# A change to a kernel

A Trainium2 kernel in Tile. Each change is traced through the code before it is run; then its result is given, and at the end why.

## The inputs

From the reference program:

~~~python
D_MODEL = 1024
BATCH = 1
SEQ = 1024
DEPTH = 2
CTX_LEN = 256
GRID_W = 64
N_EVEN = (DEPTH + 1) // 2
N_ODD = DEPTH // 2
NORM_EPS = 1e-6
F32 = jnp.float32
LRU_WIDTH = D_MODEL
LRU_HEADS = 8
LRU_HEAD_DIM = LRU_WIDTH // LRU_HEADS
LRU_CONV = 4
LRU_C = 8.0
S5_WIDTH = D_MODEL // 2
S5_GROUP = 16
S5_GROUPS = S5_WIDTH // S5_GROUP
S5_STATE = 64
S5_DT_MIN = 1e-3
S5_DT_MAX = 1e-1
EVEN_SPLITS = (LRU_WIDTH, 2 * LRU_WIDTH, 2 * LRU_WIDTH + S5_WIDTH)
EVEN_IN = 2 * LRU_WIDTH + 2 * S5_WIDTH
EVEN_MIX = LRU_WIDTH + S5_WIDTH
MLA_HEADS = 8
MLA_Q_RANK = 384
MLA_KV_RANK = 256
MLA_NOPE = 128
MLA_ROPE = 64
MLA_V = 128
MLA_WIDTH = MLA_HEADS * MLA_V
MLA_SPLITS = (MLA_Q_RANK, MLA_Q_RANK + MLA_KV_RANK, MLA_Q_RANK + MLA_KV_RANK + MLA_ROPE)
MLA_IN = MLA_Q_RANK + MLA_KV_RANK + MLA_ROPE + MLA_WIDTH
MLA_SCALE = 1.0 / math.sqrt(MLA_NOPE + MLA_ROPE)
ROPE_AXIS = MLA_ROPE // 2
ROPE_BASE = 10000.0
Q_BLOCK = 128
kernel_name = 'hybrid_rglru_s5_mla_prefix_dit'
~~~

The reference program's inputs, by name, type and shape:

~~~text
x: float32 [1, 1024, 1024]
c: float32 [1, 1024]
ctx: float32 [1, 256, 1024]
c_ctx: float32 [1024]
norm_g: float32 [2, 1024]
mod_w: float32 [2, 1024, 3072]
mod_b: float32 [2, 3072]
ev_w_in: float32 [1, 1024, 3072]
lru_conv_w: float32 [1, 4, 1024]
lru_conv_b: float32 [1, 1024]
lru_wr: float32 [1, 2, 8, 128, 128]
lru_br: float32 [1, 2, 1024]
lru_wi: float32 [1, 2, 8, 128, 128]
lru_bi: float32 [1, 2, 1024]
lru_lam: float32 [1, 2, 1024]
s5_lam_re: float32 [1, 2, 32, 64]
s5_lam_im: float32 [1, 2, 32, 64]
s5_log_dt: float32 [1, 2, 32, 64]
s5_b_re: float32 [1, 2, 32, 64, 16]
s5_b_im: float32 [1, 2, 32, 64, 16]
s5_c_re: float32 [1, 2, 32, 16, 64]
s5_c_im: float32 [1, 2, 32, 16, 64]
s5_d: float32 [1, 32, 16]
s5_glu_w: float32 [1, 512, 512]
s5_glu_b: float32 [1, 512]
ev_w_out: float32 [1, 1536, 1024]
mla_w_in: float32 [1, 1024, 1728]
mla_q_norm: float32 [1, 384]
mla_w_uq: float32 [1, 384, 1536]
mla_kv_norm: float32 [1, 256]
mla_w_ukv: float32 [1, 256, 2048]
mla_w_out: float32 [1, 1024, 1024]
final_g: float32 [1024]
~~~

## The kernel

This version passes the check below. Parts that the changes do not touch are left out, as marked.

~~~python
import math
from contextlib import ExitStack
import numpy as np
import concourse.bass as bass
import concourse.tile as tile
from concourse import mybir
F32 = mybir.dt.float32
F32R = mybir.dt.float32r
AF = mybir.ActivationFunctionType
ALU = mybir.AluOpType
PSUM = bass.MemoryType.PSUM
DRAM = bass.MemoryType.DRAM
NCTX, NLAT, NT = 256, 1024, 1280
BLK = ((0, 256), (256, 512), (768, 512))
SEG = ((0, 256, 1), (256, 1024, 0))
CH, NCH = 8, 160
EXT = NCH + 32
MAGIC = 1.5 * 2.0 ** 23
TWO_PI = float(np.float32(6.283185))
ONE_PI = TWO_PI / 2
INV_2PI = 1.0 / (2.0 * math.pi)
C1 = 6.28125
C2 = float(np.float32(np.round((2 * math.pi - C1) * 2 ** 21) / 2 ** 21))
C3 = 2 * math.pi - C1 - C2
EPS = 1e-6
SCALE = 1.0 / math.sqrt(192.0)
def shape_constants():
    ident = np.eye(128, dtype=np.float32)
    d = np.repeat(np.arange(2), 64)[:, None]
    j = 7 - np.arange(8)[None, :]
# ... lines 31 to 39 left out
    dmask[:, 0] = np.eye(16)
    inv = np.float32(10000.0) ** (-np.arange(0, 32, 2, dtype=np.float32) / np.float32(32))
    t = np.arange(NLAT)
    row = (t // 64).astype(np.float32)[:, None] * inv
    col = (t % 64).astype(np.float32)[:, None] * inv
    cosr, sinr = [], []
    for a in (row, col):
        cosr += [np.cos(a).T, np.cos(a).T]
        sinr += [-np.sin(a).T, np.sin(a).T]
    cosr, sinr = np.concatenate(cosr, 0), np.concatenate(sinr, 0)
    rope = np.stack([np.concatenate([cosr, cosr], 0), np.concatenate([sinr, sinr], 0)], 1)
    return {
        "ident": ident, "sel": np.tile(np.eye(32, 2, dtype=np.float32), (4, 1)), "kpow": kpow, "tau": tau,
        "dmask": dmask.reshape(128, 16), "rope": rope.astype(np.float32),
    }
N1_ORDER = (6, 0, 1, 2, 3, 4, 5, 7)
ROPE_ORDER = np.concatenate([np.arange(0, 16), np.arange(32, 48), np.arange(16, 32), np.arange(48, 64)])
def lay_out(x, c, ctx, c_ctx, norm_g, mod_w, mod_b, ev_w_in, lru_conv_w, lru_conv_b, lru_wr, lru_br,
            lru_wi, lru_bi, lru_lam, s5_lam_re, s5_lam_im, s5_log_dt, s5_b_re, s5_b_im, s5_c_re, s5_c_im,
            s5_d, s5_glu_w, s5_glu_b, ev_w_out, mla_w_in, mla_q_norm, mla_w_uq, mla_kv_norm, mla_w_ukv,
            mla_w_out, final_g):
    def chan(a):
        return a.reshape(*a.shape[:-1], -1, 128)
    def wtiles(w, n=128):
        k, m = w.shape
        return w.reshape(k // 128, 128, m // n, n).transpose(2, 1, 0, 3)
    def states(a):
        return a[0].transpose(0, 2, 1).reshape(128, 32)
    out = {}
    out["xT"] = np.concatenate([ctx[0], x[0]], 0).T.reshape(8, 128, NT)
    out["cT"] = np.stack([c[0], c_ctx], 0).reshape(2, 8, 128).transpose(2, 1, 0)
    out["mod_w"] = mod_w
    out["mod_b"] = mod_b.reshape(2, 3, 8, 128).transpose(3, 0, 1, 2)
    out["gains"] = np.concatenate([
        norm_g.reshape(2, 8, 128).transpose(2, 0, 1).reshape(128, 16), final_g.reshape(8, 128).T,
        mla_q_norm[0].reshape(3, 128).T, mla_kv_norm[0].reshape(2, 128).T,
        s5_glu_b[0].reshape(4, 128).T], 1)
    out["w_in"] = wtiles(ev_w_in[0])
    out["lru"] = np.concatenate([
        lru_conv_w[0].reshape(4, 8, 128).transpose(2, 1, 0),
        lru_conv_b[0].reshape(8, 128).T[:, :, None],
        lru_lam[0].reshape(2, 8, 128).transpose(2, 1, 0),
        np.stack([lru_br[0], lru_bi[0]], 1).reshape(4, 8, 128).transpose(2, 1, 0)], 2)
    out["gate_w"] = np.stack([lru_wr[0], lru_wi[0]], 1).reshape(4, 8, 128, 128).transpose(1, 2, 0, 3)
    out["s5p"] = np.stack([states(s5_lam_re), states(s5_lam_im), states(s5_log_dt)], 1)
    out["s5bc"] = np.stack(
        [a[0].transpose(0, 2, 1, 3).reshape(128, 32, 16) for a in (s5_b_re, s5_b_im)]
        + [a[0].transpose(0, 3, 1, 2).reshape(128, 32, 16) for a in (s5_c_re, s5_c_im)], 1)
    dd = s5_d[0].reshape(8, 4, 16).transpose(1, 2, 0)
    out["s5d"] = np.stack([dd, dd], 1).reshape(128, 8)
    out["glu_w"] = wtiles(s5_glu_w[0])
    out["w_out"] = wtiles(ev_w_out[0])
    wi = mla_w_in[0]
    kr = wi[:, 640:704][:, ROPE_ORDER]
    out["mla_in"] = wtiles(np.concatenate([kr, kr, wi[:, 384:640], wi[:, :384], wi[:, 704:]], 1))
    uq = mla_w_uq[0].reshape(384, 8, 192)
    out["w_uq"] = wtiles(np.concatenate(
        [uq[:, :, :128].reshape(384, 1024), uq[:, :, 128:][:, :, ROPE_ORDER].reshape(384, 512)], 1))
    ukv = mla_w_ukv[0].reshape(256, 8, 256)
    out["w_uk"] = wtiles(ukv[:, :, :128].reshape(256, 1024))
    out["w_uv"] = wtiles(ukv[:, :, 128:].reshape(256, 1024), 256)
    out["w_o"] = wtiles(mla_w_out[0])
    out.update(shape_constants())
    return {k: np.ascontiguousarray(v) for k, v in out.items()}
class Kernel:
    def __init__(self, ctx, tc, t):
        self.tc, self.nc, self.t = tc, tc.nc, t
        self.const = ctx.enter_context(tc.tile_pool(name="const", bufs=1))
        self.dram = ctx.enter_context(tc.tile_pool(name="dram", bufs=1, space=DRAM))
        self.n = 0
        self.last = self.extra = None
        self.vk = "s5"
    def pool(self, name, side="left"):
        return self.tc.alloc_tile_pool(name=name, bufs=1, side=side, reuse_waits="tile")
    def tl(self, pool, shape, tag, bufs, dtype=F32):
        self.n += 1
        return pool.tile(shape, dtype, name=f"{tag}_{self.n}", tag=tag, bufs=bufs)
    def big(self, shape=(128, NT), dtype=F32, name="b"):
        self.n += 1
        return self.slots.tile(list(shape), dtype, name=f"{name}_{self.n}", tag="big", bufs=11)
    def far(self, shape=(128, NT), dtype=F32, name="f"):
        self.n += 1
        return self.rslots.tile(list(shape), dtype, name=f"{name}_{self.n}", tag="far", bufs=16)
    def more(self, shape=(128, NT), dtype=F32, name="m"):
        if self.extra is None:
            return self.big(shape, dtype, name)
        self.n += 1
        return self.extra.tile(list(shape), dtype, name=f"{name}_{self.n}", tag="more", bufs=7)
    def qslot(self, shape, dtype=F32, name="q"):
        self.n += 1
        return self.rslots.tile(list(shape), dtype, name=f"{name}_{self.n}", tag="q", bufs=9)
    def bslot(self, shape=(128, NT), dtype=F32, name="s"):
        self.n += 1
        return self.bp.tile(list(shape), dtype, name=f"{name}_{self.n}", tag="b", bufs=8)
    def bank(self, shape, tag, bufs):
        n = math.prod(shape[1:])
        p = self.tl(self.ps, [128, 512], tag, bufs)[:, 0:n]
        if len(shape) == 2:
            return p
        names = "abc"[:len(shape) - 1]
        return p.rearrange(f"p ({' '.join(names)}) -> p {' '.join(names)}", **dict(zip(names, shape[1:])))
    def split(self, raw, pool, tag, bufs, shape):
        nc = self.nc
        self.n += 1
        hi = pool.tile(shape, F32R, name=f"{tag}_hi_{self.n}", tag=tag + "h", bufs=bufs)
        nc.scalar.copy(hi, raw)
        lo = pool.tile(shape, F32R, name=f"{tag}_lo_{self.n}", tag=tag + "l", bufs=bufs)
        nc.vector.tensor_sub(lo, raw, hi.bitcast(F32))
        return hi, lo
    def weights(self, src, k, n=128):
        nc = self.nc
        self.n += 1
        raw = self.wp.tile([128, k, n], F32, name=f"wraw_{self.n}", tag="wraw", bufs=1)
        nc.sync.dma_start(raw, src)
        return self.split(raw, self.wp, "w", 2, [128, k, n])
    def mm3(self, out, w, x, start, stop):
        mm = self.nc.tensor.matmul
        mm(out, w[0], x[0], start=start, stop=False)
        mm(out, w[0], x[1], start=False, stop=False)
        mm(out, w[1], x[0], start=False, stop=stop)
    def table(self, *a, **k):
        if self.last is None:
            self.last = self.nc.scalar.activation(*a, **k)
        else:
            with self.tc.issue_after(self.last.ins):
                self.last = self.nc.scalar.activation(*a, **k)
    def load_const(self):
        nc, t = self.nc, self.t
        def ld(name):
            a = self.const.tile(list(t[name].shape), F32, name=f"c_{name}", tag=f"c_{name}")
            nc.sync.dma_start(a, t[name])
            return a
        self.cT = ld("cT")
# ... lines 173 to 178 left out
        self.ones = c.tile([128, 128], F32, name="ones")
        nc.vector.memset(self.ones, 1.0)
        self.eps = c.tile([128, 1], F32, name="eps")
        nc.vector.memset(self.eps, EPS)
        self.half_pi = c.tile([128, 1], F32, name="half_pi")
        nc.vector.memset(self.half_pi, math.pi / 2)
        self.cs = c.tile([128, 8, 32], F32, name="cs")
        nc.vector.memset(self.cs, 0.0)
        nc.scalar.activation(self.cs[:, :, 0:2], self.cT, AF.Silu)
        self.gneg = c.tile([128, 29], F32, name="gneg")
        nc.vector.tensor_scalar(self.gneg, self.gains[:, 0:29], -1.0, None, ALU.mult)
        self.mod = {}
        for layer, part in ((0, 0), (0, 1), (0, 2), (1, 0), (1, 1), (1, 2)):
            self.mod[layer, part] = c.tile([128, 2, 8], F32, name=f"mod{layer}{part}")
    def mod_load(self, runs, alloc):
        nc, t = self.nc, self.t
        tiles = []
        for j in range(4):
            m = alloc([128, 2, 512], name="mw")
            c0 = 0
            for layer, part, k0, nk in runs:
                a = part * 1024 + 128 * k0
                nc.sync.dma_start(m[:, :, c0:c0 + 128 * nk],
                                  t["mod_w"][layer, 256 * j:256 * j + 256, a:a + 128 * nk].rearrange("(a p) c -> p a c", a=2))
                c0 += 128 * nk
            tiles.append(m)
        return tiles
    def mod_unit(self, runs, tiles, alloc, tag="s5", bufs=2):
        nc = self.nc
        pm = self.bank([128, 512], tag, bufs)
        for kt in range(8):
            g = 32 * (kt % 4)
            nc.tensor.matmul(pm[g:g + 32, :], self.cs[:, kt, :], tiles[kt // 2][:, kt % 2], start=(kt < 4), stop=(kt >= 4))
        row = alloc([128, 512], name="mrow")
        nc.vector.tensor_copy(row, pm)
        pt = self.bank([128, 4, 2], tag, bufs)
        for cc in range(4):
            nc.tensor.matmul(pt[:, cc], row[:, 128 * cc:128 * cc + 128], self.sel, start=True, stop=True)
        c0 = 0
        for layer, part, k0, nk in runs:
            for i in range(2):
                nc.vector.tensor_add(self.mod[layer, part][:, i, k0:k0 + nk], pt[:, c0:c0 + nk, i],
                                     self.mod_b[:, layer, part, k0:k0 + nk])
            c0 += nk
    def norm_scale(self, layer, k0, nk):
        sc = self.mod[layer, 1]
        g = self.gneg[:, 8 * layer + k0:8 * layer + k0 + nk]
        for i in range(2):
            self.nc.vector.scalar_tensor_tensor(sc[:, i, k0:k0 + nk], sc[:, i, k0:k0 + nk], 1.0, g, ALU.add, ALU.mult)
    def neg_rstd(self, banks, r, n):
        nc = self.nc
        for ps, s, z in banks:
            nc.scalar.activation(r[:, s:s + z], ps, AF.Ln, bias=self.eps, scale=1.0 / n)
        for ps, s, z in banks:
            e = r[:, s:s + z]
            t = self.row((128, z))
            nc.scalar.activation(e, e, AF.Exp, scale=-0.5)
            nc.scalar.activation(t, e, AF.Square, scale=math.sqrt(0.5 / n))
            nc.vector.scalar_tensor_tensor(t, ps, n * EPS, t, ALU.add, ALU.mult)
            nc.vector.scalar_tensor_tensor(e, t, -1.5, e, ALU.add, ALU.mult)
        return r
    def column_sums(self, acc, n=NT, tag="g", bufs=3):
        blocks = BLK if n == NT else [(s, min(512, n - s)) for s in range(0, n, 512)]
        banks = []
        for s, z in blocks:
            p = self.bank([128, z], tag, bufs)
            self.nc.tensor.matmul(p, self.ones, acc[:, s:s + z], start=True, stop=True)
            banks.append((p, s, z))
        return banks
    def s5_small(self):
        nc, t, c, sp = self.nc, self.t, self.const, self.sp
        tt, ts, stt = nc.vector.tensor_tensor, nc.vector.tensor_scalar, nc.vector.scalar_tensor_tensor
        LR, LI, LD = self.s5p[:, 0], self.s5p[:, 1], self.s5p[:, 2]
        sm = sp.tile([128, 12, 32], F32, name="s5small")
        dt, lr, th, n_, u, den, nr, fr, fi, x1, x2 = (sm[:, i] for i in range(11))
        self.s5_rho = c.tile([128, 32], F32, name="s5rho")
        self.s5_u8 = c.tile([128, 32], F32, name="s5u8")
# ... lines 256 to 264 left out
        NP = 19
        v = sp.tile([128, 32, NP], F32, name="s5v", tag="vx", bufs=4)
        w = sp.tile([128, 32, NP], F32, name="s5w", tag="vx", bufs=4)
        bc = lambda a, k: a.unsqueeze(2).to_broadcast([128, 32, k])
        kpow = sp.tile([128, 2, NP], F32, name="s5k")
# ... lines 270 to 275 left out
        sn = sp.tile([128, 32, NP], F32, name="s5sin")
        hs = sp.tile([128, 32, NP], F32, name="s5half")
# ... lines 278 to 301 left out
        ccp = sp.tile([128, 2, 32, 16], F32, name="s5c")
        nc.sync.dma_start(ccp, t["s5bc"][:, 2:4])
        bb = sp.tile([128, 2, 33, 16], F32, name="s5bb")
# ... lines 305 to 316 left out
    def s5_weights(self, Pre, Pim, bb, ccp):
        nc, sp = self.nc, self.sp
        tt, stt = nc.vector.tensor_tensor, nc.vector.scalar_tensor_tensor
        scr = self.s5scr = self.dram.tile([16, 128, 4, 2, 128], F32, name="s5scr")
        seq = self.s5seq = self.dram.tile([32, 16, 256], F32, name="s5seq")
        Kt = sp.tile([128, 8, 144], F32, name="s5K")
# ... lines 323 to 325 left out
        for Q in range(8):
# ... lines 327 to 364 left out
            for g4 in range(4):
                g = 4 * Q + g4
                o = pk[32 * g4:32 * g4 + 32]
                for k in range(2):
                    C = Cs[k][:, g4].rearrange("p m h -> p (m h)")
# ... lines 370 to 385 left out
        for kt in range(8):
# ... lines 387 to 393 left out
        for kt in range(1, 8):
# ... lines 395 to 415 left out
    def row(self, shape=(128, 512), name="row"):
        return self.tl(self.rp, list(shape), "row", 2)
    def w_in(self, nts, evacs):
        ws = [self.weights(self.t["w_in"][nt], 8) for nt in nts]
        ps = [[self.bank([128, z], tag, 3) for _, z in BLK] for tag, _ in zip(("mm", "g"), nts)]
        def part(w, p, b, kt):
            s, z = BLK[b]
            self.mm3(p[b], (w[0][:, kt], w[1][:, kt]), tuple(a[:, s:s + z] for a in self.n0[kt]), kt == 0, kt == 7)
# ... lines 424 to 432 left out
        for evac, p in zip(evacs, ps):
            for b, (s, z) in enumerate(BLK):
                evac(p[b], s, z)
    def chunks_in(self, nts, outs):
        nc = self.nc
        evacs, tiles = [], []
        for _ in nts:
            o = self.big([128, CH, NCH], name="chunks")
            def evac(p, s, z, o=o):
                nc.scalar.copy(o[:, ::-1, s // CH:(s + z) // CH], p.rearrange("p (c j) -> p j c", j=CH))
            evacs.append(evac)
            tiles.append(o)
        self.w_in(nts, evacs)
        for o, d in zip(tiles, outs):
            nc.gpsimd.dma_start(d, o)
    def fill(self, n=1):
        for _ in range(n):
            if self.fillers:
                self.raw_in(*self.fillers.pop(0))
    def raw_in(self, nt, out):
        nc = self.nc
        self.w_in((nt,), (self.raw_evac(out),))
    def raw_evac(self, out):
        def evac(p, s, z):
            o = self.row((128, z))
            self.nc.scalar.copy(o, p)
            self.nc.sync.dma_start(out[:, s:s + z], o)
        return evac
    def lru_prep(self):
# ... lines 462 to 479 left out
        self.lru_s = self.const.tile([128, 2, 8, 2], F32, name="lrus")
# ... lines 481 to 487 left out
        def evac(p, s, z):
            nc.scalar.copy(x[:, s:s + z], p)
            nc.scalar.activation(u[:, s:s + z], p, AF.Identity, bias=cw(4), scale=cw(2))
        self.w_in((h,), (evac,))
        stt = nc.vector.scalar_tensor_tensor
        for s, z, _ in SEG:
# ... lines 494 to 497 left out
    def head_mix(self, h, u, us):
# ... lines 499 to 537 left out
        nc.gpsimd.dma_start(self.mixdr[h], hs[0])
    def s5t(self, shape, tag, bufs=1):
        return self.tl(self.sp, shape, tag, bufs)
    def s5_tables(self, b):
# ... lines 542 to 556 left out
    def s5_batch(self, b, cos, sn):
# ... lines 558 to 564 left out
        U = self.s5t([128, 2, NCH], "U", 2)
# ... lines 566 to 570 left out
        H = self.s5t([128, 4 * EXT + 2], "H")
# ... lines 572 to 587 left out
        Hv = H[:, 1:1 + 4 * EXT].rearrange("p (k g c) -> p k g c", k=2, g=2)
        nc.gpsimd.memset(Hv[0:64, :, :, 0:1], 0.0)
        nc.gpsimd.memset(Hv[64:128, :, :, EXT - 1:EXT], 0.0)
        nc.gpsimd.tensor_copy(Hv[64:128, :, :, 0:32], Hv[64:128, :, :, NCH:EXT])
        Hn = Hv[:, :, :, 0:NCH]
        tt(t2, sn[:, ::-1], Hn[:, ::-1], ALU.mult)
        R = S
# ... lines 595 to 597 left out
        for g in range(2):
            nc.tensor.matmul(p[:, g], w[:, 4, g], U[:, g], start=True, stop=False)
            nc.tensor.matmul(p[:, g], w[:, 2, g], R[:, 0, g], start=False, stop=False)
            nc.tensor.matmul(p[:, g], w[:, 3, g], R[:, 1, g], start=False, stop=True)
        y = self.s5t([128, 2, NCH], "y")
        nc.scalar.copy(y, p)
        for g in range(2):
            c0 = (2 * b + g) * 16
            nc.sync.dma_start(self.ydr[c0:c0 + 16].rearrange("h j c -> j h c"), y[:, g])
    def s5_act(self):
        nc = self.nc
        self.ys = ys = []
        for i in range(4):
            y = self.big(name="yg")
            nc.sync.dma_start(y, self.ydr[128 * i:128 * i + 128].rearrange("p j c -> p (j c)"))
            nc.scalar.activation(y, y, AF.Gelu_apprx_tanh)
            ys.append((y, *self.split_big(y, alloc=self.bslot if i < 3 else self.big)))
    def s5_glu(self):
        nc = self.nc
        by_chunk = lambda a: a.rearrange("p (c j) -> p j c", j=CH)
        ys, gbs = self.ys, []
        for i in range(4):
            gb = self.big(name="gb")
            nc.sync.dma_start(gb, self.gbdr[128 * i:128 * i + 128])
            nc.scalar.activation(gb, gb, AF.Silu)
            gbs.append(by_chunk(gb))
        for i in range(4):
            w = self.weights(self.t["glu_w"][i], 4)
            g = self.big(name="glu")
            for s, z in BLK:
                p = self.bank([128, z], "g", 3)
                for kt in range(4):
                    self.mm3(p, (w[0][:, kt], w[1][:, kt]), (ys[kt][1][:, s:s + z], ys[kt][2][:, s:s + z]), kt == 0, kt == 3)
                nc.scalar.activation(g[:, s:s + z], p, AF.Sigmoid, bias=self.gains[:, 29 + i:30 + i])
            nc.vector.tensor_mul(g, g, ys[i][0])
            nc.vector.tensor_mul(gbs[i], g.rearrange("p (j c) -> p j c", j=CH), gbs[i])
            self.mix[8 + i] = self.split_big(gbs[i].rearrange("p j c -> p c j").rearrange("p c j -> p (c j)"), alloc=self.bslot if i < 3 else self.big)
    def mix_a(self, h):
        nc = self.nc
        m, g = self.big(name="mixa"), self.big(name="ga")
        nc.sync.dma_start(m, self.mixdr[h])
        nc.sync.dma_start(g, self.gadr[h])
        nc.scalar.activation(g, g, AF.Silu)
        nc.vector.tensor_mul(m, m, g)
        self.mix[h] = self.split_big(m, alloc=self.far)
    def split_big(self, m, width=NT, alloc=None):
        nc, alloc = self.nc, alloc or self.big
        hi = alloc([128, width], F32R, name="hi")
        nc.scalar.copy(hi, m)
        lo = alloc([128, width], F32R, name="lo")
        nc.vector.tensor_sub(lo, m, hi.bitcast(F32))
        return hi, lo
    def layer0(self):
        nc, tc = self.nc, self.tc
        dr = lambda name, shape: self.dram.tile(shape, F32, name=name)
        self.udr, self.ydr = (dr(n, [512, CH, NCH]) for n in ("udr", "ydr"))
        self.gbdr = dr("gbdr", [512, NT])
        self.mixdr, self.gadr, self.x1dr = (dr(n, [8, 128, NT]) for n in ("mixdr", "gadr", "x1dr"))
        self.rp = self.pool("rows")
        self.slots = self.pool("L")
        self.wp = self.pool("wp", "right")
        self.rslots = self.pool("n0", "right")
        self.norm0()
        self.gp = self.pool("gw")
        self.sp = self.pool("setup")
        urows = lambda d, i: d[128 * i:128 * i + 128]
        gbs = [(20 + i, urows(self.gbdr, i)) for i in range(4)]
# ... lines 665 to 672 left out
        for h in range(8):
# ... lines 674 to 679 left out
            if h < 3:
                for _ in range(2 if h else 4):
                    next(step)
            if h == 2:
                self.sp.release()
                self.sp = self.pool("sp")
                self.chunks_in((18, 19), [urows(self.udr, i) for i in (2, 3)])
                tabs = [self.s5_tables(b) for b in range(2)]
            if h > 2:
                for b in range(3 * h - 9, 3 * h - 6):
                    self.s5_batch(b, *tabs[b])
                    if b < 14:
                        tabs.append(self.s5_tables(b + 2))
                self.fill()
        self.fill()
        self.s5_batch(15, *tabs[15])
        self.sp.release()
        self.gp.release()
        self.bp = self.pool("B")
        self.s5_act()
        self.fill(len(self.fillers) - 2)
        last = [self.fillers.pop(0) for _ in range(2)]
        evs = [self.raw_evac(o) for _, o in last]
        self.w_in([nt for nt, _ in last], evs)
        for h in range(8):
            self.mix_a(h)
        self.s5_glu()
        self.out0()
    def out0(self):
        nc = self.nc
        runs = [((1, part, 4 * u, 4),) for part in (1, 0, 2) for u in range(2)]
        gt = self.mod[0, 2]
        acc = self.bslot([128, NT], name="acc1")
        for dt in range(8):
            ws = [self.weights(self.t["w_out"][dt, :, 6 * i:6 * i + 6], 6) for i in range(2)]
            xr = self.big([128, NT], name="xr")
            nc.sync.dma_start(xr, self.t["xT"][dt])
            ps = [self.bank([128, z], "g" if dt % 2 else "mm", 3) for _, z in BLK]
            for n, w in enumerate(ws):
                for p, (s, z) in zip(ps, BLK):
                    for k in range(6):
                        x = self.mix[6 * n + k]
                        self.mm3(p, (w[0][:, k], w[1][:, k]), tuple(a[:, s:s + z] for a in x), n + k == 0, n * k == 5)
            for p, (s, z), i in zip(ps, BLK, (1, 0, 0)):
                nc.vector.scalar_tensor_tensor(xr[:, s:s + z], p, gt[:, i, dt:dt + 1], xr[:, s:s + z], ALU.mult, ALU.add)
            if dt < 7:
                nc.gpsimd.dma_start(self.x1dr[dt], xr)
            else:
                nc.gpsimd.dma_start(self.x1dr[dt], xr)
                self.x17 = xr
            if dt == 0:
                nc.scalar.activation(acc, xr, AF.Square)
            else:
                sq = self.big([128, NT], name="sq1")
                nc.scalar.activation(sq, xr, AF.Square)
                nc.vector.tensor_add(acc, acc, sq)
            if dt < 6:
                self.mod_unit(runs[dt], self.mod_load(runs[dt], self.big), self.row)
        self.norm_scale(1, 0, 8)
        self.sums1 = self.column_sums(acc)
    def norm1(self):
        nc = self.nc
        self.n1 = {}
        sh = self.mod[1, 0][:, ::-1]
        for dt in N1_ORDER:
            al = self.far if dt < 6 else self.big
            hi = al([128, NT + 2], F32R, name="n1hi")
            lo = al([128, NT + 2], F32R, name="n1lo")
            if dt == 7:
                x = self.x17
            else:
                x = self.big(name="n1x")
                nc.sync.dma_start(x, self.x1dr[dt])
            nc.scalar.copy(hi[:, 256:258], sh[:, :, dt])
            nc.vector.tensor_sub(lo[:, 256:258], sh[:, :, dt], hi.bitcast(F32)[:, 256:258])
            for s, z, i in ((0, 256, 1), (258, NLAT, 0)):
                e = slice(s, s + z)
                xs = x[:, 0:256] if i else x[:, 256:]
                sc = self.mod[1, 1][:, i, dt:dt + 1]
                nc.scalar.activation(hi[:, e], xs, AF.Copy, scale=sc)
                nc.vector.scalar_tensor_tensor(lo[:, e], xs, sc, hi.bitcast(F32)[:, e], ALU.mult, ALU.subtract)
            self.n1[dt] = hi, lo
    def proj1(self, nt, lat, spread=False, alloc=None):
        nc = self.nc
        w = self.weights(self.t["mla_in"][nt], 8)
        n = NLAT if lat else NT
        o = (alloc or self.big)([128, n], name="pr")
        bias = self.wp.tile([128, 2], F32, name=f"bias{nt}", tag="bias", bufs=4)
        off = NCTX if lat else 0
        if lat:
            blocks = [(256 + 342 * i, 342) for i in range(3)]
        else:
            blocks = [(0, 258), (258, 512), (770, 512)]
        ps = [self.bank([128, z], "mm", 3) for _, z in blocks]
        if spread:
            order = [(b, kt) for kt in N1_ORDER for b in range(3)]
        else:
            order = [(b, kt) for b in range(3) for kt in N1_ORDER]
        for b, kt in order:
            s, z = blocks[b]
            self.mm3(ps[b], (w[0][:, kt], w[1][:, kt]), tuple(a[:, s:s + z] for a in self.n1[kt]),
                     kt == N1_ORDER[0], kt == N1_ORDER[-1])
        for p, (s, z) in zip(ps, blocks):
            if s <= 256 < s + z:
                nc.vector.tensor_copy(bias, p[:, 256 - s:258 - s])
            for a, b in ((s, min(s + z, 256)), (max(s, 258), s + z)):
                if a < b:
                    t0 = a - (2 if a >= 258 else 0)
                    nc.vector.tensor_mul(o[:, t0 - off:t0 - off + b - a], p[:, a - s:b - s], self.rstd1[:, t0:t0 + b - a])
        return o, bias
    def low_rank(self, nts, lat):
        nc = self.nc
        n = NLAT if lat else NT
        segs = ((0, NLAT, 1),) if lat else ((0, NCTX, 0), (NCTX, NLAT, 1))
        os = []
        for m, nt in enumerate(nts):
            o, bias = self.proj1(nt, lat)
            for s, z, i in segs:
                nc.vector.tensor_scalar(o[:, s:s + z], o[:, s:s + z], bias[:, i:i + 1], None, ALU.add)
            os.append(o)
            if m == 0:
                acc = self.big([128, n], name="acc")
                nc.scalar.activation(acc, o, AF.Square)
            else:
                sq = self.big([128, n], name="sq")
                nc.scalar.activation(sq, o, AF.Square)
                nc.vector.tensor_add(acc, acc, sq)
        return os, self.column_sums(acc, n), n
    def normed(self, os, sums, n, g0, alloc):
        nc = self.nc
        r = self.neg_rstd(sums, self.big([128, n], name="rq"), 128 * len(os))
        res = []
        for m, o in enumerate(os):
            nc.vector.scalar_tensor_tensor(o, o, self.gneg[:, g0 + m:g0 + m + 1], r, ALU.mult, ALU.mult)
            res.append(self.split_big(o, n, alloc))
        return res
    def load_rope(self, alloc):
        self.rope_t = []
        for i in range(2):
            r = alloc([128, NLAT], name="rope")
            self.nc.sync.dma_start(r, self.t["rope"][:, i])
            self.rope_t.append(r)
    def rope(self, dst, src, s, alloc):
        nc = self.nc
        sw = alloc([128, NLAT], name="sw")
        nc.vector.stream_shuffle(sw, src[:, s:s + NLAT], [(i + 16) % 32 for i in range(32)])
        nc.vector.tensor_mul(sw, sw, self.rope_t[1])
        nc.vector.tensor_mul(dst[:, s:s + NLAT], src[:, s:s + NLAT], self.rope_t[0])
        nc.vector.tensor_add(dst[:, s:s + NLAT], dst[:, s:s + NLAT], sw)
    def layer1(self):
        nc = self.nc
        self.norm1()
        self.rstd1 = self.neg_rstd(self.sums1, self.bslot(name="rs1"), 1024)
        self.gdr = self.dram.tile([8, 128, NLAT], F32, name="gdr")
        kr, bias = self.proj1(0, False, True)
        kv = self.low_rank((1, 2), False)
        self.load_rope(self.big)
        for s, z, i in ((0, NCTX, 0), (NCTX, NLAT, 1)):
            nc.vector.tensor_scalar(kr[:, s:s + z], kr[:, s:s + z], bias[:, i:i + 1], None, ALU.add)
        self.rope(kr, kr, NCTX, self.big)
        self.kr = self.split_big(kr, alloc=self.bslot)
        self.gate1(0)
        self.ckv = self.normed(*kv, 27, self.bslot)
        for h in range(1, 8):
            self.gate1(h)
        q = self.low_rank((3, 4, 5), True)
        self.rslots.release()
        self.at1 = self.pool("at1", "right")
        self.rslots = self.pool("Q", "right")
        self.cq = self.normed(*q, 24, self.big)
        self.queries()
        self.rslots.release()
        self.at2 = self.pool("at2", "right")
    def gate1(self, h):
        g, bias = self.proj1(6 + h, True)
        self.nc.scalar.activation(g, g, AF.Silu, bias=bias[:, 1:2])
        self.nc.gpsimd.dma_start(self.gdr[h], g)
    def make_q(self, nt):
        w = self.weights(self.t["w_uq"][nt], 3)
        for s in (0, 512):
            p = self.bank([128, 512], "mm", 3)
            for kt in range(3):
                self.mm3(p, (w[0][:, kt], w[1][:, kt]), tuple(a[:, s:s + 512] for a in self.cq[kt]), kt == 0, kt == 2)
            yield slice(s, s + 512), p
    def queries(self):
        nc = self.nc
        self.qdr = self.dram.tile([8, 128, 2, NLAT], F32R, name="qdr")
        self.qrdr = self.dram.tile([8, 128, NLAT], F32R, name="qrdr")
        self.load_rope(self.qslot)
        self.vs = {0: [None] * 10}
        vfs = self.make_v(0, self.vs[0])
        self.k0, kfs = self.make_k(0)
        for pr in range(4):
            q = self.qslot([128, NLAT], name="qr")
            for e, p in self.make_q(8 + pr):
                nc.scalar.copy(q[:, e], p)
            self.rope(q, q, 0, self.qslot)
            hi, lo = self.split_big(q, NLAT, self.qslot)
            for r in range(2):
                d = self.qrdr[2 * pr + r]
                own, other = slice(64 * r, 64 * r + 64), slice(64 - 64 * r, 128 - 64 * r)
                nc.gpsimd.dma_start(d[own], hi[own])
                nc.gpsimd.dma_start(d[other], lo[own])
            for h in (2 * pr, 2 * pr + 1):
                qh, ql = self.qslot([128, NLAT], F32R, name="qh"), self.qslot([128, NLAT], F32R, name="ql")
                for e, p in self.make_q(h):
                    nc.scalar.copy(qh[:, e], p)
                    nc.vector.tensor_sub(ql[:, e], p, qh.bitcast(F32)[:, e])
                nc.gpsimd.dma_start(self.qdr[h, :, 0], qh)
                nc.gpsimd.dma_start(self.qdr[h, :, 1], ql)
            if pr == 0:
                for f in vfs + kfs:
                    f()
    def load_q(self, h):
        nc = self.nc
        q = []
        for i in range(2):
            q.append(self.tl(self.at2, [128, NLAT], "q", 4, F32R))
            nc.gpsimd.dma_start(q[i], self.qdr[h, :, i])
        qr = self.tl(self.at2, [128, NLAT], "qr", 2, F32R)
        nc.gpsimd.dma_start(qr, self.qrdr[h])
        sg = self.big([128, NLAT], name="sgl")
        nc.sync.dma_start(sg, self.gdr[h])
        return q, qr, sg
    def make_v(self, pr, res):
        nc = self.nc
        w = self.weights(self.t["w_uv"][pr], 2, 256)
        def piece(t):
            p = self.bank([128, 256], self.vk, 2)
            for kt in range(2):
                x = tuple(a[:, 128 * t:128 * t + 128] for a in self.ckv[kt])
                self.mm3(p, x, (w[0][:, kt], w[1][:, kt]), kt == 0, kt == 1)
            v = self.tl(self.at1, [128, 2, 256], "v", 20, F32R)
            nc.scalar.copy(v[:, 0], p)
            nc.vector.tensor_sub(v[:, 1], p, v.bitcast(F32)[:, 0])
            res[t] = (v[:, 0], v[:, 1])
        return [lambda t=t: piece(t) for t in range(10)]
    def make_k(self, h):
        nc = self.nc
        w = self.weights(self.t["w_uk"][h], 2)
        kh, kl = self.big(dtype=F32R, name="kh"), self.big(dtype=F32R, name="kl")
        def piece(s, z):
            p = self.bank([128, z], self.vk, 2)
            for kt in range(2):
                self.mm3(p, (w[0][:, kt], w[1][:, kt]), tuple(a[:, s:s + z] for a in self.ckv[kt]), kt == 0, kt == 1)
            nc.scalar.copy(kh[:, s:s + z], p)
            nc.vector.tensor_sub(kl[:, s:s + z], p, kh.bitcast(F32)[:, s:s + z])
        return (kh, kl), [lambda b=b: piece(*b) for b in BLK]
    def attention(self):
        nc = self.nc
        self.odr = self.dram.tile([8, 128, NLAT], F32, name="odr")
        self.vk = "pt"
        units = [(h, p) for h in range(8) for p in range(NLAT // 256)]
        st = {}
        mm = nc.tensor.matmul
        def products(u, e, d, s, z):
            h, p_ = u
            k, q, qr, _, _ = st[h]
            hb = 64 * (h % 2)
            c0 = 256 * p_ + 128 * e
            qs, ks = slice(c0, c0 + 128), slice(s, s + z)
            mm(d, q[0][:, qs], k[0][:, ks], start=True, stop=False)
            mm(d, q[0][:, qs], k[1][:, ks], start=False, stop=False)
            mm(d, q[1][:, qs], k[0][:, ks], start=False, stop=False)
            mm(d, qr[:, qs], self.kr[0][:, ks], start=False, stop=False)
            mm(d, qr[hb:hb + 64, qs], self.kr[1][hb:hb + 64, ks], start=False, stop=True)
        class Rows:
            def __init__(r, u, e):
                r.u, r.e = u, e
                r.sm = self.tl(self.at2, [128, 12], "sm", 6)
                r.S = [None] * 3
            def lat(r, n):
                r.S[n] = self.bank([128, 512], "S", 4)
                products(r.u, r.e, r.S[n], BLK[n][0], 512)
            def top(r, n):
                nc.vector.reduce_max(r.sm[:, n:n + 1], r.S[n], axis=mybir.AxisListType.X)
            def exps(r):
                sm = r.sm
                nc.vector.reduce_max(sm[:, 3:4], sm[:, 0:3], axis=mybir.AxisListType.X)
                nc.vector.tensor_scalar(sm[:, 4:5], sm[:, 3:4], -SCALE, None, ALU.mult)
                r.P = self.bslot(name="P") if r.e else self.big(name="P")
                for n, (s, z) in enumerate(BLK):
                    nc.scalar.activation(r.P[:, s:s + z], r.S[n], AF.Exp, bias=sm[:, 4:5], scale=SCALE,
                                         accum_out=sm[:, 5 + n:6 + n])
            def normalise(r):
                sm = r.sm
                nc.vector.reduce_sum(sm[:, 8:9], sm[:, 5:8], axis=mybir.AxisListType.X)
                nc.vector.reciprocal(sm[:, 9:10], sm[:, 8:9])
                nc.vector.tensor_scalar(r.P, r.P, sm[:, 9:10], None, ALU.mult)
        def ctx_scores(rows):
            c = self.bank([128, 2, 256], "Sc", 1)
            for r in rows:
                r.S[0] = c[:, r.e]
                products(r.u, r.e, r.S[0], 0, 256)
        class Flip:
            def __init__(f, rows, t2):
                f.t2 = t2
                f.pt = self.bank([128, 2, 2, 128], "pt", 2)
                for i in range(2):
                    for r in rows:
                        key = 128 * (2 * t2 + i)
                        nc.tensor.transpose(f.pt[:, i, r.e], r.P[:, key:key + 128], self.ident)
                f.ptv = f.pt.rearrange("p i e q -> p i (e q)")
                f.hi = self.tl(self.at2, [128, 2, 256], "ph", 3, F32R)
                f.lo = self.tl(self.at2, [128, 2, 256], "pl", 3, F32R)
                nc.scalar.copy(f.hi, f.ptv)
            def rest(f):
                nc.vector.tensor_sub(f.lo, f.ptv, f.hi.bitcast(F32))
        def weigh(u, pv, f):
            h = u[0]
            vv = [tuple(a[:, 128 * (h % 2):128 * (h % 2) + 128] for a in vs[h // 2][2 * f.t2 + i]) for i in range(2)]
            for i in range(2):
                mm(pv, vv[i][0], f.hi[:, i], start=(f.t2 + i == 0), stop=False)
                mm(pv, vv[i][1], f.hi[:, i], start=False, stop=False)
            for i in range(2):
                mm(pv, vv[i][0], f.lo[:, i], start=False, stop=(f.t2 == 4 and i == 1))
        def finish(u, pv):
            h, p_ = u
            _, _, _, sg, o = st[h]
            cs = slice(256 * p_, 256 * p_ + 256)
            nc.vector.tensor_mul(o[:, cs], pv, sg[:, cs])
            if p_ == 3:
                nc.gpsimd.dma_start(self.odr[h], o)
        with self.tc.manual_schedule():
            extra = []
            def fill(n=1):
                for _ in range(n):
                    if extra:
                        extra.pop(0)()
            vs = self.vs
            st[0] = (self.k0, *self.load_q(0), self.big([128, NLAT], name="oh"))
            prev = None
            for n in range(len(units) + 1):
                u = units[n] if n < len(units) else None
                if u and u[0] < 7:
                    h, nxt = u[0] + 1, u[0] // 2 + 1
                    if u[1] == 0:
                        nq = self.load_q(h)
                        nk, fs = self.make_k(h)
                        st[h] = (nk, *nq, self.big([128, NLAT], name="oh"))
                        if nxt < 4:
# ... lines 1021 to 1026 left out
                if u:
                    r0, r1 = Rows(u, 0), Rows(u, 1)
                    r0.lat(1)
                    r0.lat(2)
                    r0.top(1)
                if prev:
# ... lines 1033 to 1051 left out
                if u:
                    r1.lat(1)
                if prev:
                    weigh(pu, pv, f0)
# ... lines 1056 to 1060 left out
                if u:
                    r1.lat(2)
                if prev:
                    weigh(pu, pv, f1)
# ... lines 1065 to 1078 left out
                if prev:
                    def late_(pu=pu, pv=pv, x=f4):
                        weigh(pu, pv, x)
                        finish(pu, pv)
                    if not u:
                        late_()
                else:
                    late_ = None
                if u:
                    prev = (u, (r0, r1), late_)
        self.at2.release()
        self.at1.release()
    def out1(self):
        nc = self.nc
        self.rslots = self.pool("D", "right")
        os = []
        for h in range(8):
            o = self.big([128, NLAT], name="o")
            nc.sync.dma_start(o, self.odr[h])
            os.append(self.split_big(o, NLAT, self.far))
        xs = []
# ... lines 1100 to 1129 left out
def program(tc, t, upto=None):
    with ExitStack() as ctx:
        k = Kernel(ctx, tc, t)
        for phase in ((k.load_const, k.layer0, k.layer1), (k.attention,), (k.out1,)):
            with tc.tile_pool(name="ps", bufs=1, space=PSUM, reuse_waits="tile") as k.ps:
                for step in phase:
                    step()
def kernel(**inputs):
    import concourse.bacc as bacc
    from concourse.bass_utils import run_bass_kernel_spmd
    arrays = lay_out(**{k: np.asarray(v) for k, v in inputs.items()})
    nc = bacc.Bacc("TRN2", target_bir_lowering=False, num_devices=1)
    t = {k: nc.dram_tensor(f"in_{k}", a.shape, F32, kind="ExternalInput").ap() for k, a in arrays.items()}
    t["out"] = nc.dram_tensor("out_xT", (8, 128, NLAT), F32, kind="ExternalOutput").ap()
    with tile.TileContext(nc) as tc:
        program(tc, t)
    r = run_bass_kernel_spmd(nc, [{f"in_{k}": a for k, a in arrays.items()}], core_ids=[0])
    return np.ascontiguousarray(r.results[0]["out_xT"].reshape(1024, NLAT).T)[None]
~~~

## The check

Each version is built for the chip and then run in the instruction-level simulator with its race detector on. The run must end, and the outputs must be finite and agree with the reference within bounds. A version can fail by a data race, a semaphore race, a deadlock, NaN or inf, wrong values, a read of memory that it has not written, or a refusal by the build. The simulator fills memory that was never written with NaN and refuses most reads of bytes that still belong to an earlier tile. Tile gives a tile its slot at its first write; tiles of one tag take their slots in the order in which the code first writes them, while other ready work may be reordered; a deadlock over slots is found when the kernel is built.

## Change 1, to the kernel above

~~~diff
--- before.py
+++ after.py
@@ -52,7 +52,6 @@
         "ident": ident, "sel": np.tile(np.eye(32, 2, dtype=np.float32), (4, 1)), "kpow": kpow, "tau": tau,
         "dmask": dmask.reshape(128, 16), "rope": rope.astype(np.float32),
     }
-N1_ORDER = (6, 0, 1, 2, 3, 4, 5, 7)
 ROPE_ORDER = np.concatenate([np.arange(0, 16), np.arange(32, 48), np.arange(16, 32), np.arange(48, 64)])
 def lay_out(x, c, ctx, c_ctx, norm_g, mod_w, mod_b, ev_w_in, lru_conv_w, lru_conv_b, lru_wr, lru_br,
             lru_wi, lru_bi, lru_lam, s5_lam_re, s5_lam_im, s5_log_dt, s5_b_re, s5_b_im, s5_c_re, s5_c_im,
@@ -125,9 +124,6 @@
             return self.big(shape, dtype, name)
         self.n += 1
         return self.extra.tile(list(shape), dtype, name=f"{name}_{self.n}", tag="more", bufs=7)
-    def qslot(self, shape, dtype=F32, name="q"):
-        self.n += 1
-        return self.rslots.tile(list(shape), dtype, name=f"{name}_{self.n}", tag="q", bufs=9)
     def bslot(self, shape=(128, NT), dtype=F32, name="s"):
         self.n += 1
         return self.bp.tile(list(shape), dtype, name=f"{name}_{self.n}", tag="b", bufs=8)
@@ -722,11 +718,8 @@
                         self.mm3(p, (w[0][:, k], w[1][:, k]), tuple(a[:, s:s + z] for a in x), n + k == 0, n * k == 5)
             for p, (s, z), i in zip(ps, BLK, (1, 0, 0)):
                 nc.vector.scalar_tensor_tensor(xr[:, s:s + z], p, gt[:, i, dt:dt + 1], xr[:, s:s + z], ALU.mult, ALU.add)
-            if dt < 7:
-                nc.gpsimd.dma_start(self.x1dr[dt], xr)
-            else:
-                nc.gpsimd.dma_start(self.x1dr[dt], xr)
-                self.x17 = xr
+            nc.gpsimd.dma_start(self.x1dr[dt], xr)
+            self.x17 = xr
             if dt == 0:
                 nc.scalar.activation(acc, xr, AF.Square)
             else:
@@ -741,7 +734,7 @@
         nc = self.nc
         self.n1 = {}
         sh = self.mod[1, 0][:, ::-1]
-        for dt in N1_ORDER:
+        for dt in range(8):
             al = self.far if dt < 6 else self.big
             hi = al([128, NT + 2], F32R, name="n1hi")
             lo = al([128, NT + 2], F32R, name="n1lo")
@@ -749,7 +742,7 @@
                 x = self.x17
             else:
                 x = self.big(name="n1x")
-                nc.sync.dma_start(x, self.x1dr[dt])
+                nc.gpsimd.dma_start(x, self.x1dr[dt])
             nc.scalar.copy(hi[:, 256:258], sh[:, :, dt])
             nc.vector.tensor_sub(lo[:, 256:258], sh[:, :, dt], hi.bitcast(F32)[:, 256:258])
             for s, z, i in ((0, 256, 1), (258, NLAT, 0)):
@@ -772,13 +765,13 @@
             blocks = [(0, 258), (258, 512), (770, 512)]
         ps = [self.bank([128, z], "mm", 3) for _, z in blocks]
         if spread:
-            order = [(b, kt) for kt in N1_ORDER for b in range(3)]
+            order = [(b, kt) for kt in range(8) for b in range(3)]
         else:
-            order = [(b, kt) for b in range(3) for kt in N1_ORDER]
+            order = [(b, kt) for b in range(3) for kt in range(8)]
         for b, kt in order:
             s, z = blocks[b]
             self.mm3(ps[b], (w[0][:, kt], w[1][:, kt]), tuple(a[:, s:s + z] for a in self.n1[kt]),
-                     kt == N1_ORDER[0], kt == N1_ORDER[-1])
+                     kt == 0, kt == 7)
         for p, (s, z) in zip(ps, blocks):
             if s <= 256 < s + z:
                 nc.vector.tensor_copy(bias, p[:, 256 - s:258 - s])
@@ -787,13 +780,13 @@
                     t0 = a - (2 if a >= 258 else 0)
                     nc.vector.tensor_mul(o[:, t0 - off:t0 - off + b - a], p[:, a - s:b - s], self.rstd1[:, t0:t0 + b - a])
         return o, bias
-    def low_rank(self, nts, lat):
+    def low_rank(self, nts, lat, alloc=None):
         nc = self.nc
         n = NLAT if lat else NT
         segs = ((0, NLAT, 1),) if lat else ((0, NCTX, 0), (NCTX, NLAT, 1))
         os = []
         for m, nt in enumerate(nts):
-            o, bias = self.proj1(nt, lat)
+            o, bias = self.proj1(nt, lat, alloc=alloc)
             for s, z, i in segs:
                 nc.vector.tensor_scalar(o[:, s:s + z], o[:, s:s + z], bias[:, i:i + 1], None, ALU.add)
             os.append(o)
@@ -840,16 +833,16 @@
         self.kr = self.split_big(kr, alloc=self.bslot)
         self.gate1(0)
         self.ckv = self.normed(*kv, 27, self.bslot)
-        for h in range(1, 8):
+        for h in range(1, 6):
             self.gate1(h)
-        q = self.low_rank((3, 4, 5), True)
+        q = self.low_rank((3, 4, 5), True, self.far)
+        self.gate1(6)
+        self.cq = self.normed(*q, 24, self.big)
+        self.gate1(7)
         self.rslots.release()
         self.at1 = self.pool("at1", "right")
-        self.rslots = self.pool("Q", "right")
-        self.cq = self.normed(*q, 24, self.big)
+        self.at2 = self.pool("at2", "right")
         self.queries()
-        self.rslots.release()
-        self.at2 = self.pool("at2", "right")
     def gate1(self, h):
         g, bias = self.proj1(6 + h, True)
         self.nc.scalar.activation(g, g, AF.Silu, bias=bias[:, 1:2])
@@ -863,41 +856,41 @@
             yield slice(s, s + 512), p
     def queries(self):
         nc = self.nc
-        self.qdr = self.dram.tile([8, 128, 2, NLAT], F32R, name="qdr")
-        self.qrdr = self.dram.tile([8, 128, NLAT], F32R, name="qrdr")
-        self.load_rope(self.qslot)
+        self.qdr = self.dram.tile([8, 128, NLAT], F32, name="qdr")
+        self.qrdr = self.dram.tile([4, 128, NLAT], F32, name="qrdr")
+        self.load_rope(self.big)
         self.vs = {0: [None] * 10}
         vfs = self.make_v(0, self.vs[0])
-        self.k0, kfs = self.make_k(0)
+        self.k0, kfs = self.make_k(0, self.bslot)
         for pr in range(4):
-            q = self.qslot([128, NLAT], name="qr")
+            q = self.big([128, NLAT], name="qr")
             for e, p in self.make_q(8 + pr):
                 nc.scalar.copy(q[:, e], p)
-            self.rope(q, q, 0, self.qslot)
-            hi, lo = self.split_big(q, NLAT, self.qslot)
-            for r in range(2):
-                d = self.qrdr[2 * pr + r]
-                own, other = slice(64 * r, 64 * r + 64), slice(64 - 64 * r, 128 - 64 * r)
-                nc.gpsimd.dma_start(d[own], hi[own])
-                nc.gpsimd.dma_start(d[other], lo[own])
+            self.rope(q, q, 0, self.big)
+            nc.gpsimd.dma_start(self.qrdr[pr], q)
             for h in (2 * pr, 2 * pr + 1):
-                qh, ql = self.qslot([128, NLAT], F32R, name="qh"), self.qslot([128, NLAT], F32R, name="ql")
+                q = self.big([128, NLAT], name="qn") if h % 2 else self.qraw()
                 for e, p in self.make_q(h):
-                    nc.scalar.copy(qh[:, e], p)
-                    nc.vector.tensor_sub(ql[:, e], p, qh.bitcast(F32)[:, e])
-                nc.gpsimd.dma_start(self.qdr[h, :, 0], qh)
-                nc.gpsimd.dma_start(self.qdr[h, :, 1], ql)
+                    nc.scalar.copy(q[:, e], p)
+                nc.gpsimd.dma_start(self.qdr[h], q)
             if pr == 0:
                 for f in vfs + kfs:
                     f()
+    def qraw(self):
+        return self.tl(self.at2, [128, NLAT], "qraw", 1)
     def load_q(self, h):
         nc = self.nc
-        q = []
-        for i in range(2):
-            q.append(self.tl(self.at2, [128, NLAT], "q", 4, F32R))
-            nc.gpsimd.dma_start(q[i], self.qdr[h, :, i])
+        raw = self.qraw()
+        nc.sync.dma_start(raw, self.qdr[h])
+        q = self.split(raw, self.at2, "q", 2, [128, NLAT])
+        raw = self.qraw()
+        own = slice(64 * (h % 2), 64 * (h % 2) + 64)
+        other = slice(64 - own.start, 128 - own.start)
+        for e in (own, other):
+            nc.sync.dma_start(raw[e], self.qrdr[h // 2, own])
         qr = self.tl(self.at2, [128, NLAT], "qr", 2, F32R)
-        nc.gpsimd.dma_start(qr, self.qrdr[h])
+        nc.scalar.copy(qr, raw)
+        nc.vector.tensor_sub(qr[other], raw[other], qr.bitcast(F32)[other])
         sg = self.big([128, NLAT], name="sgl")
         nc.sync.dma_start(sg, self.gdr[h])
         return q, qr, sg
@@ -914,10 +907,10 @@
             nc.vector.tensor_sub(v[:, 1], p, v.bitcast(F32)[:, 0])
             res[t] = (v[:, 0], v[:, 1])
         return [lambda t=t: piece(t) for t in range(10)]
-    def make_k(self, h):
+    def make_k(self, h, alloc=None):
         nc = self.nc
         w = self.weights(self.t["w_uk"][h], 2)
-        kh, kl = self.big(dtype=F32R, name="kh"), self.big(dtype=F32R, name="kl")
+        kh, kl = ((alloc or self.big)(dtype=F32R, name=n) for n in ("kh", "kl"))
         def piece(s, z):
             p = self.bank([128, z], self.vk, 2)
             for kt in range(2):
@@ -957,7 +950,7 @@
                 sm = r.sm
                 nc.vector.reduce_max(sm[:, 3:4], sm[:, 0:3], axis=mybir.AxisListType.X)
                 nc.vector.tensor_scalar(sm[:, 4:5], sm[:, 3:4], -SCALE, None, ALU.mult)
-                r.P = self.bslot(name="P") if r.e else self.big(name="P")
+                r.P = self.bslot(name="P") if r.e and r.u[0] else self.big(name="P")
                 for n, (s, z) in enumerate(BLK):
                     nc.scalar.activation(r.P[:, s:s + z], r.S[n], AF.Exp, bias=sm[:, 4:5], scale=SCALE,
                                          accum_out=sm[:, 5 + n:6 + n])
~~~

### Trace

**1. The hunks in order.**
- `N1_ORDER` goes; `norm1` and both `proj1` orders use `range(8)`, with flags `kt == 0` and `kt == 7`.
- `qslot` and its pool "Q" (9 × 4096 bytes) go.
- `out0` always writes `x1dr` and sets `self.x17` on each `dt`.
- `norm1` reloads `x1dr` by `nc.gpsimd`.
- `low_rank` takes `alloc`; its q outputs move from `big` to `far`.
- `layer1`: gates 6 and 7 move around `normed(q)`; `at1` and `at2` open together after `gate1(7)`.
- `queries` stores raw F32 into `qdr` and `qrdr`; temporaries use `big` and the new `qraw` (tag "qraw", one slot).
- `load_q` splits after reload. `make_k(0)` uses `bslot`. P of row 1 at head 0 uses `big`.

**2. Names.** Does a printed line still use a removed name? All `N1_ORDER` uses in `proj1` and the loop in `norm1` are replaced, and every printed `qslot` call lies in `queries` and is replaced. Part of `out1` is left out; its printed start uses only `big` and `far`. `bslot(dtype=..., name=...)` matches its signature, as does `big`. Nothing printed breaks.

**3. `x17` and the order in `norm1`.** After the loop, `x17` is the `xr` of dt 7, and `if dt == 7` reads that one. With the new order, dt 0 to 5 write 12 `far` tiles and six passing `n1x` in `big`; dt 6 writes hi, lo and `n1x`; dt 7 writes hi and lo. The most held in `big` is `x17`, four n1 tiles and a transient `n1x` or two, beside the two `mix[11]` tiles whose readers are all in `out0`. That is under 11. The DMA reading `x1dr[dt]` follows a write to the same DRAM tile, so the dependency is tracked even on another queue. Closed.

**4. Accumulation flags.** With `spread`, the order is (0,0),(1,0),(2,0),(0,1)…(2,7). Each of three blocks has its own bank of tag "mm". `mm3` gives start on the first of three products at kt 0 and stop on the last at kt 7. By the Trainium skill's PSUM page, start clears bits over its own 2 KiB bank, so three open groups in three banks do not disturb one another.

**5. `far` in `low_rank((3, 4, 5), True, self.far)`.** n1 holds 12 of 16 slots; three outputs make 15. `normed` reads them before `self.rslots.release()`. No shortage.

**6. `big` during layer 1.** Four n1 tiles (dt 6, 7) stay until `gate1(7)`. In `normed`: rq plus six cq tiles, so 4 + 1 + 6 = 11. `gate1(7)` then writes g: does it deadlock? rq is free once the third `scalar_tensor_tensor` has run, and that needs no result of gate 7, so g takes rq's slot: 4 + 6 + 1 = 11. acc, sq, the earlier rope tables and gate 6's g have readers that precede and need none of this. The q sums occupy two "g" banks across `gate1(6)`, while the gate uses "mm". It fits exactly.

**7. `big` in `queries`.** cq 6 and rope 2 make 8, with three slots left. First trip: qr and sw make 10; odd head's qn can reuse either, or take the eleventh. Middle and last trips repeat this as the DMA out releases qr and qn. Even heads take `qraw`, freed by its DMA. No tile waits for a later one.

**8. `bslot` for k0.** Held: kr 2, ckv 4, rs1 1, so kh takes the eighth and kl waits for rs1. Who last reads rs1? `proj1` inside `gate1(7)`, earlier in the code and independent of k0. Then kr 2 + ckv 4 + k0 2 = 8.
In attention, `if r.e and r.u[0]` first asks for a "b" slot at unit (1,0), n = 4. The last products on k0 belong to (0,3), emitted at n = 3. Two slots then alternate, and P of unit n is read by the flips at n + 1. No circle.

**9. `big` in attention.** Oh tiles take slots at first write, inside `finish`, which `late_` delays.
- n = 1 to 3: sg0, sg1, oh0, k1 (2), old P 2, new P 2: 9.
- n = 4: k1 2, sg0, sg1, sg2, oh0, old P 2 (both `big`), new P 1, and k2 2 as its pieces run: 11.
- n = 8: k2 2, k3 2, sg 3, oh1, P 2: 10.

Could `sgl` block the sync queue before the weights loads? At the start of n = 4 only 7 tiles are held, so sg2 is the eighth and gets its slot at once. The calls of `fill` and `late_` are left out; 11 holds even if all of k2 is written within n = 4 and sg0 and oh0 last through it.

**10. `load_q` under the manual order.** `raw` waits for the last readers of the sole `qraw` slot: at h = 0 the DMA of head 6, afterwards the copy and subtraction of the previous load. The second `raw` waits for the split's copy and subtraction, which wait for a "qh"/"ql" slot. With two slots each, the slot for h + 1 belonged to h − 1, whose products end in the preceding iteration. The scalar copy of `qr` then waits on DMAs that need only earlier instructions. No instruction waits on a later one.

**11. Values of q.** Old: hi and lo taken from PSUM. New: `nc.scalar.copy(q[:, e], p)` keeps fp32, and `split` makes the same hi and lo. Tags "qh" and "ql" are separate, and F32R is kept for the matmul.
For h = 1: own = 64:128, other = 0:64; both halves of `raw` are loaded from `qrdr[0, 64:128]`. The copy writes hi to all 128 partitions, then `qr[other]` becomes raw − hi in place. That matches the old own = hi, other = lo. Both Vector inputs start at partition 0 (64 for even h), the same quadrant, so the Vector page's hang model does not apply. All bytes of `raw` are written before reading. `qrdr` has four pairs, indexed `h // 2` ≤ 3.

**12. Space.** at1: 20 × 2048 = 40960. at2: qh, ql, qr 24576; qraw 4096; ph, pl 12288; sm 288, or 768 at 128 each. Together 82208 to 82688. The n0 pool in the same place holds 16 × 5128 = 82048 (82432 if rounded to 32 bytes), so the growth over that is at most 640 bytes. Other printed pools then: big 11 × 5128 = 56408, B 40960, rows 4096, wp about 20480 plus bias. With 82688 that is about 204632 of about 212992, leaving some 8 KiB for constants. The printed constants (ones, cs, gneg, mod, lrus and small ones) come to a few KiB; some are left out. A narrow but plausible fit.

**13. Pools.** Right stack: wp, at1, at2; released at2, then at1. After n0's release no printed line calls `far` until `out1` assigns pool "D".

**14. Weighing.** No fault follows from the steps. The riskiest new access is the P and key traffic in `big` at n = 4, exactly 11 slots; the line giving `make_k(0, self.bslot)` keeps k0 out of it. Constant space and the unseen schedule lines leave some doubt, chiefly toward a deadlock. The forecast is a pass.

Verdict before the run: it passes the check (chance of passing: 82 in 100).

### Result

The version passed the check.

## Why change 1 passed

A near version deadlocked:

~~~text
DeadlockException: Deadlock detected!
Tile qraw_1341_9060 (needed by I-9061, InstDMACopy from kernel.py::890) is waiting for a slot of tag 'qraw' of pool 'at2' (bufs=1); all of that tag's slots are held by qraw_1339_9054.
Tile P_1251_8575 (needed by I-8576, InstActivation from kernel.py::955) is waiting for a slot of tag 'b' of pool 'B' (bufs=8); all of that tag's slots are held by hi_1039_6878, hi_1051_6991, hi_1053_6996, kh_1135_7952, kl_1136_7953, lo_1040_6880, lo_1052_6993, lo_1054_6998.
Tile Sc_1258_8616 (needed by I-8617, InstMatmult from kernel.py::934) is waiting for a slot of tag 'Sc' of pool 'ps' (bufs=1); all of that tag's slots are held by Sc_1247_8537.
[cut]
~~~

From that version to this one:

~~~diff
--- before.py
+++ after.py
@@ -951,5 +951,5 @@
                 nc.vector.reduce_max(sm[:, 3:4], sm[:, 0:3], axis=mybir.AxisListType.X)
                 nc.vector.tensor_scalar(sm[:, 4:5], sm[:, 3:4], -SCALE, None, ALU.mult)
-                r.P = self.bslot(name="P") if r.e else self.big(name="P")
+                r.P = self.bslot(name="P") if r.e and r.u[0] else self.big(name="P")
                 for n, (s, z) in enumerate(BLK):
                     nc.scalar.activation(r.P[:, s:s + z], r.S[n], AF.Exp, bias=sm[:, 4:5], scale=SCALE,
~~~

The place most open to breaking is tag "b" of pool "B", with 8 slots. During head 0, `kr` holds 2, `ckv` 4 and, since `self.k0, kfs = self.make_k(0, self.bslot)`, k0 another 2: all 8. k0 is read by the products of every unit of head 0. The line that keeps this right is `r.P = self.bslot(name="P") if r.e and r.u[0] else self.big(name="P")`: at head 0 row 1's P goes to `big`, and "b" is first asked at unit (1,0), after k0's last products.

The near version had `if r.e`. Its message says so: `P_1251_8575` waits for tag 'b', held by three hi/lo pairs and `kh_1135_7952`, `kl_1136_7953`, which are 8 tiles. P cannot be written until k0 is freed, and k0 cannot be freed until later units run in the manual order. The waits of `Sc_1258_8616` and `qraw_1341_9060` are likely consequences: Sc_1247 is read by the blocked exponentials, and the qraw pair belongs to a load issued after them.

In the kernel before the change k0 lay in `big`, so "b" kept two slots for P. The deciding rule, that a tile waits for its tag's slot, is in the message; the counts come from the code.

On a chip. No chip run of this version is shown, and a pass in the simulator leaves that open.

The trace in hindsight. Step 8 decided it: "kr 2 + ckv 4 + k0 2 = 8", with P asking for "b" first at unit (1,0). The near version's holders are those 8 tiles.

Step 14 is false: it says `make_k(0, self.bslot)` "keeps k0 out of it" at n = 4. By step 8, k0's last products are at n = 3, so it would be gone from `big` anyway. That line matters in `queries`, where cq 6, rope 2 and k0 2 make 10, and qr with sw would need 12 of 11. The guarding line is the `r.u[0]` test.

Steps 9 and 12 leaned on left-out lines (the fill and `late_` calls, the constants). The pass settles both doubts for this build: no deadlock, and the space fits.

To carry over. When a change moves a long-lived tile into another pool's tag, list every tile live in that tag until the moved tile's last reader, and, if these fill the tag's slots, check that any later request for the tag inside that span goes elsewhere.
